# A change to a kernel

A Trainium2 kernel in Tile. Each change is traced through the code before it is run; then its result is given, and at the end why.

## The inputs

From the reference program:

~~~python
D_MODEL = 1024
BATCH = 1
SEQ = 256
DEPTH = 1
D_MIX = D_MODEL
ATTN_WIDTH = D_MIX // 2
CONV_WIDTH = D_MIX - ATTN_WIDTH
N_HEADS = 8
HEAD_DIM = ATTN_WIDTH // N_HEADS
CONV_KERNEL = 31
MOBA_BLOCK = 256
MOBA_TOPK = 3
Q_CHUNK = 64
ROPE_THETA = 10000.0
D_FF = -(-8 * D_MODEL // (3 * 256)) * 256
EPS = 1e-6
D_IN = 3 * ATTN_WIDTH + 2 * CONV_WIDTH
kernel_name = "hymba_conformer_moba_swiglu"
_drawn_inputs = setup_inputs
def setup_inputs(seed: int = 0) -> dict:
    key = jax.random.key(seed)
    ks = jax.random.split(key, 16)
    f32 = jnp.float32
    L = DEPTH
    def nrm(k, shape, scale):
        return jax.random.normal(k, shape, f32) * scale
    return {
        "x": jax.random.normal(ks[0], (BATCH, SEQ, D_MODEL), f32),
        "norm1_g": 1.0 + nrm(ks[1], (L, D_MODEL), 0.02),
        "w_in": nrm(ks[2], (L, D_MODEL, D_IN), D_MODEL ** -0.5),
        "glu_b": nrm(ks[3], (L, 2 * CONV_WIDTH), 0.02),
        "q_norm_g": 1.0 + nrm(ks[4], (L, HEAD_DIM), 0.02),
        "k_norm_g": 1.0 + nrm(ks[5], (L, HEAD_DIM), 0.02),
        "dw_w": nrm(ks[6], (L, CONV_KERNEL, CONV_WIDTH), CONV_KERNEL ** -0.5),
        "dw_b": nrm(ks[7], (L, CONV_WIDTH), 0.02),
        "conv_ln_g": 1.0 + nrm(ks[8], (L, CONV_WIDTH), 0.02),
        "conv_ln_b": nrm(ks[9], (L, CONV_WIDTH), 0.02),
        "w_out": nrm(ks[10], (L, D_MIX, D_MODEL), D_MIX ** -0.5),
        "norm2_g": 1.0 + nrm(ks[11], (L, D_MODEL), 0.02),
        "w_gate": nrm(ks[12], (L, D_MODEL, D_FF), D_MODEL ** -0.5),
        "w_up": nrm(ks[13], (L, D_MODEL, D_FF), D_MODEL ** -0.5),
        "w_down": nrm(ks[14], (L, D_FF, D_MODEL), D_FF ** -0.5),
    }
def setup_inputs(seed=0):
    import zlib
    import numpy as np
    out = dict(_drawn_inputs(seed))
    spreads = {}
    factors = {'norm1_g': 4.977,
     'glu_b': 6.43,
     'q_norm_g': 8.0,
     'k_norm_g': 8.0,
     'dw_b': 9.299,
     'conv_ln_g': 19.186,
     'conv_ln_b': 19.161,
     'norm2_g': 4.096}
    for name, (base, spread) in spreads.items():
        noise = np.random.default_rng([zlib.crc32(name.encode()), seed]).standard_normal(out[name].shape)
        drawn = base * np.exp(spread * noise) if base else spread * noise
        out[name] = __import__('jax').numpy.asarray(drawn.astype(out[name].dtype))
    for name, factor in factors.items():
        out[name] = (out[name] * factor).astype(out[name].dtype)
    return out
~~~

## The kernel

This version passes the check below.

~~~python
from contextlib import ExitStack
import numpy as np
import concourse.bass as bass
import concourse.tile as tile
from concourse import mybir
F32 = mybir.dt.float32
F32R = mybir.dt.float32r
I32 = mybir.dt.int32
BF16 = mybir.dt.bfloat16
AF = mybir.ActivationFunctionType
ALU = mybir.AluOpType
AX = mybir.AxisListType
P = 128
D = 1024
T = 256
NT = T // P
KT = D // P
W = 512
H = 8
HD = 64
FF = 2816
NF = FF // P
TAPS = 31
EPS = 1e-6
NB = 47
BW = 2048
PIECE = 1024
WRAP = 60
R3 = 2 * WRAP + 1
COLS = 2 * P + 2 * WRAP
WARM = 18
RAW = 4
WGT = 7
LEAD = 4
HEAD_EXP = 1
HF_WAIT = 3
LN_WAIT = 2
NORM_WAIT = 3
CG_STEP = 6
SQ_STEP = 10
SPECTRA = 21
PW_GAP = 3
K_GAP = 2
Q_GAP = 2
QT_WAIT = 2
KT_WAIT = 3
S_WAIT = 4
GLU0_WAIT = 3
L1 = 8
L2 = 28
W_FIRST = 1
SWAP = 31
SS_WAIT = 4
RES_WAIT = 0
TURN_WAIT = 2
EVICT = 1
LAST = 4
SUMS_WAIT = 6
WIDTHS = (W, W, W, T, W, W)
STARTS = (0, 512, 1024, 1536, 1792, 2304)
SHARED = (1, 2, 4, 5)
HOMES = ("big_h", "big_l", "side")
FIRST_TURN = 3
TURNS = "pppppppppspsppssspssppspssspsspsppspssspsspspspssspspssppppppp"
def _order():
    plain = [("g", 0, z, kh, a) for kh in range(2) for z in range(2) for a in range(2)]
    plain += [("h", 3, 0, kh, a) for kh in range(2) for a in range(2)]
    plain += [("f", f) for f in (*range(4), 12, 13, *range(4, 12), *range(14, NF))]
    units = {"p": iter(plain), "s": iter([("s", c, j) for c in SHARED for j in range(7)])}
    return [next(units[turn]) for turn in TURNS]
def _plan():
    base = 14
    block = {}
    for c, width in enumerate(WIDTHS):
        for z in range(2 if width == W else 1):
            for kh in range(2):
                block[c, z, kh] = base
                base += 1
    loads, sources, homes = list(range(2, 14)), [], {}
    for i in range(14):
        sources += [(i, 0, None, ()), (i, 1, None, (("load",),))]
    quarters = [[block[c, z, kh] for z in range(2) for kh in range(2)] for c in SHARED]
    for n, (b11, b21, b12, b22) in enumerate(quarters):
        for j, b in enumerate((b11, b12, b22)):
            homes[b] = HOMES[(n + j) % 3]
    for kind, *unit in _order():
        if kind != "s":
            i, a = (base + unit[0] // 2, unit[0] % 2) if kind == "f" else (block[tuple(unit[:3])], unit[3])
            if a == 0:
                loads.append(i)
            sources.append((i, a, None, (("load",),) if a else ()))
            continue
        c, j = unit
        n = SHARED.index(c)
        b11, b21, b12, b22 = quarters[n]
        after = (None,) * 4 if n + 1 == len(SHARED) else quarters[n + 1]
        i, add, more, then = ((b11, None, None, None), (b11, b12, (b12, b22), None), (b11, b22, (b11, b21), None),
                              (b21, None, None, "load"), (b12, None, None, after[0]), (b22, None, None, after[2]),
                              (b11, None, None, after[3]))[j]
        if i == b21:
            loads.append(i)
        for a in range(2):
            acts = (("add",) + more,) if more else ()
            if a and then is not None:
                acts += (("load",),) if then == "load" else (("home", then),)
            sources.append((i, a, add, acts))
    return loads, sources, homes, quarters[0]
def _round12(a):
    i = np.ascontiguousarray(a, np.float32).view(np.uint32).astype(np.uint64)
    i = (i + 0x7FF + ((i >> 12) & 1)) & ~np.uint64(0xFFF)
    return i.astype(np.uint32).view(np.float32)
def _parts(a):
    hi = _round12(a)
    return np.stack([hi, a - hi], 1)
def _constants():
    def odd(n, at):
        ang = np.pi * ((np.arange(n // 2)[None, :] * 2 + 1) * np.asarray(at)[:, None] % (2 * n)) / n
        return np.cos(ang), np.sin(ang)
    c, s = odd(T, np.arange(T))
    fwd = _parts(np.concatenate([c, -s], 1).astype(np.float32).reshape(NT, P, T).transpose(1, 0, 2))
    inv = np.zeros((3, P, T))
    inv[0], inv[1] = 2 / T * c.T, -2 / T * s.T
    wrapped = np.arange(TAPS - 1)
    c, s = (2 / WRAP * a.T for a in odd(WRAP, TAPS - 1 + wrapped))
    inv[2, :R3 - 1, :TAPS - 1] = np.concatenate([c, -c, -s, -s], 0)
    inv[2, R3 - 1, :P] = 1
    inv = _parts(inv.astype(np.float32).transpose(1, 0, 2))
    c, s = odd(WRAP, wrapped)
    ends = np.zeros((32, R3 - 1), np.float32)
    ends[32 - len(wrapped):] = np.concatenate([c, -s, c, -s], 1)
    hi = _round12(ends)
    ends = np.concatenate([hi, ends - hi, hi], 0)
    lag = TAPS - 1 - np.arange(TAPS)
    (c, s), (cw, sw) = odd(T, lag), odd(WRAP, lag)
    fw = np.concatenate([c, -s, cw, -sw, -sw, cw], 1).astype(np.float32)
    hi = _round12(fw)
    taps = np.zeros((96, COLS + P), np.float32)
    taps[0:TAPS, :COLS], taps[32:32 + TAPS, :COLS], taps[64:64 + TAPS, :COLS] = hi, hi, fw - hi
    taps[TAPS, COLS:] = taps[32 + TAPS, COLS:] = 1
    out = {"fwd": fwd, "inv": inv, "ends": ends, "taps": taps}
    freq = np.power(np.float32(10000.0), -np.arange(0, HD, 2, dtype=np.float32) / np.float32(HD)).astype(np.float32)
    ang = np.arange(T, dtype=np.float32)[:, None] * freq[None, :]
    cos, sin = np.cos(ang.astype(np.float64)), np.sin(ang.astype(np.float64))
    tab = np.concatenate([cos, cos, -sin, sin], 1).astype(np.float32)
    out["rope"] = np.ascontiguousarray(tab.reshape(NT, P, 2 * HD).transpose(1, 0, 2))
    q, k = np.arange(P)[:, None], np.arange(P)[None, :]
    tri = np.where(k <= q, 0.0, -1e30)
    out["mask"] = np.concatenate([tri, np.zeros((P, P)), tri], 1).astype(np.float32)
    out["ident"] = np.eye(P, dtype=np.float32)
    return out
def keep_order(nc, tc):
    info = lambda: mybir.DependencyInfo(mybir.DependencyClass.NoSync, mybir.DependencyReason.DATA)
    last = {}
    for ins in list(nc.cur_bb.bb.instructions):
        if not hasattr(ins, "engine") or type(ins).__name__.startswith("BassTile"):
            continue
        if ins.engine in last:
            tc.add_manual_dep(ins, last[ins.engine].name, info(), reason="order")
        last[ins.engine] = ins
def build(nc, tc, t):
    with ExitStack() as ctx:
        _build(nc, tc, t, ctx)
    keep_order(nc, tc)
def _build(nc, tc, t, ctx):
    pool = lambda name, bufs=1, **kw: ctx.enter_context(tc.tile_pool(name=name, bufs=bufs, **kw))
    const = pool("const")
    keep = pool("keep")
    raw = pool("raw", RAW)
    wgt = pool("wgt", WGT)
    psum = pool("psum", 1, space=bass.MemoryType.PSUM)
    early_ctx = ExitStack()
    early = early_ctx.enter_context(tc.tile_pool(name="early", bufs=1))
    def mm_bank(name, cols=512):
        return psum.tile([P, cols], F32, name=name, tag="mm", bufs=4)
    def t_bank(name, tag="t"):
        return psum.tile([P, 512], F32, name=name, tag=tag, bufs=2)
    def work(name, tag, bufs, shape=(P, W), dt=F32):
        return early.tile(list(shape), dt, name=name, tag=tag, bufs=bufs)
    def put(pl, name, shape, eng=nc.sync, **kw):
        tl = pl.tile(shape, F32, name="c_" + name, **kw)
        eng.dma_start(tl, t[name])
        return tl
    heads3 = lambda ap: ap.rearrange("p (h d) -> p h d", h=H)
    tasks = []
    now = [0]
    def spawn(gen, wait=0):
        tasks.append([now[0] + wait, gen])
    def step():
        for task in list(tasks):
            while task in tasks and task[0] <= now[0]:
                try:
                    task[0] = now[0] + next(task[1])
                except StopIteration:
                    tasks.remove(task)
        now[0] += 1
    blocks, pieces = {}, []
    loads, sources, homes, first_shared = _plan()
    def load(i):
        if i in homes:
            pl = late_pool[0] if homes[i] == "side" else keep
            r = pl.tile([P, BW], F32, name=f"raw{i}", tag=homes[i])
        else:
            r = raw.tile([P, BW], F32, name=f"raw{i}", tag="raw")
        nc.sync.dma_start(r, t["w"][i - 2])
        blocks[i] = r
    def load_next():
        if loads:
            load(loads.pop(0))
    def split(dst, src, eng):
        nc.scalar.activation(dst[0], src, AF.Copy)
        eng.tensor_tensor(dst[1], src, dst[0].bitcast(F32), op=ALU.subtract)
    def new_piece():
        j = len(pieces)
        pieces.append([wgt.tile([P, PIECE], F32R, name=f"w{s}{j}", tag="w" + s) for s in "hl"])
        return pieces[-1], j
    waiting = []
    late_pool = [None]
    cut = lambda a: slice(a * PIECE, (a + 1) * PIECE)
    def feed(upto):
        while len(pieces) <= min(upto + 1, len(sources) - 1):
            dst, j = new_piece()
            i, a, add, then = sources[j]
            src = blocks[i][:, cut(a)]
            if add is not None:
                nc.vector.tensor_tensor(src, src, blocks[add][:, cut(a)], op=ALU.add)
            nc.scalar.activation(dst[0], src, AF.Copy)
            waiting.append((dst, src, j))
        while waiting and waiting[0][2] <= upto:
            dst, src, j = waiting.pop(0)
            i, a, add, then = sources[j]
            nc.vector.tensor_tensor(dst[1], src, dst[0].bitcast(F32), op=ALU.subtract)
            for what, *args in then:
                if what == "load":
                    load_next()
                elif what == "home":
                    load(args[0])
                else:
                    to, more = args
                    nc.gpsimd.dma_start(blocks[to][:, cut(a)], t["w"][more - 2][:, cut(a)], accum_op=ALU.add)
    def wpart(j, a):
        return [p[:, a * W:(a + 1) * W] for p in pieces[j]]
    def wtile(col, width):
        j, c = divmod(col, PIECE)
        return [p[:, c:c + width] for p in pieces[j]]
    def mm3(out, lhs, rhs, start, stop):
        nc.tensor.matmul(out, lhs[0], rhs[0], start=start, stop=False)
        nc.tensor.matmul(out, lhs[0], rhs[1], start=False, stop=False)
        nc.tensor.matmul(out, lhs[1], rhs[0], start=False, stop=stop)
    def seed(y, v):
        nc.vector.tensor_scalar(y.bitcast(I32), v.bitcast(I32), -0.5, 0x5F3759DF, op0=ALU.mult, op1=ALU.add)
    def newton(y, v, a):
        for _ in range(3):
            nc.gpsimd.tensor_tensor(a, y, y, op=ALU.mult)
            nc.gpsimd.tensor_tensor(a, a, v, op=ALU.mult)
            nc.gpsimd.tensor_scalar(a, a, -0.5, 1.5, op0=ALU.mult, op1=ALU.add)
            nc.gpsimd.tensor_tensor(y, y, a, op=ALU.mult)
    def rsqrt(pl, v, n, name):
        y = pl.tile([P, n], F32, name=name)
        a = pl.tile([P, n], F32, name=name + "a")
        seed(y, v)
        for _ in range(3):
            nc.vector.scalar_tensor_tensor(a, y, -0.5, y, op0=ALU.mult, op1=ALU.mult)
            nc.vector.tensor_tensor(a, a, v, op=ALU.mult)
            nc.vector.scalar_tensor_tensor(y, a, 1.5, y, op0=ALU.add, op1=ALU.mult)
        return y
    zeros = const.tile([P, T], BF16, name="zeros")
    nc.vector.memset(zeros, 0.0)
    one = const.tile([P, 1], F32, name="one")
    nc.vector.memset(one, 1.0)
    table = const.tile([P, 1], F32, name="table")
    g1 = put(const, "g1", [P, KT], nc.scalar)
    nc.scalar.activation(table, one, AF.Sigmoid)
    xT, w0 = [], []
    for j in range(KT // 2):
        r = raw.tile([P, BW], F32, name=f"first{j}", tag="raw")
        for kt in range(2):
            row = r[:, kt * (W + T):(kt + 1) * (W + T)]
            nc.sync.dma_start(row, t["first"][2 * j + kt])
            w0.append(row[:, 0:W])
            xT.append(row[:, W:])
    warm = t_bank("warm")
    for _ in range(WARM):
        nc.tensor.matmul(warm[:, 0:T], zeros[:, 0:P], zeros, start=True, stop=True)
    xh = keep.tile([P, KT, T], F32R, name="xh", tag="big_h")
    xl = keep.tile([P, KT, T], F32R, name="xl", tag="big_l")
    def split_x(kt):
        nc.scalar.activation(xh[:, kt, :], xT[kt], AF.Copy, scale=g1[:, kt:kt + 1])
        yield
        nc.vector.scalar_tensor_tensor(xl[:, kt, :], xT[kt], g1[:, kt:kt + 1], xh[:, kt, :].bitcast(F32),
                                       op0=ALU.mult, op1=ALU.subtract)
        yield
    def split_w(dst, src):
        nc.scalar.activation(dst[0], src, AF.Copy)
        yield
        nc.vector.tensor_tensor(dst[1], src, dst[0].bitcast(F32), op=ALU.subtract)
        yield
    xtok = []
    def load_xtok(i):
        xtok.append(early.tile([P, D], F32, name=f"xtok{i}", tag=("hh", "hl")[i]))
        nc.sync.dma_start(xtok[i], t["xtok"][i])
    for kt in range(KT):
        if kt % 2 == 0:
            dst, _ = new_piece()
        sl = slice(kt % 2 * W, kt % 2 * W + W)
        both = [split_x(kt), split_w([p[:, sl] for p in dst], w0[kt])]
        if kt < W_FIRST:
            both.reverse()
        for _ in range(2):
            for s in both:
                next(s)
        if kt == 1:
            load_next()
            rope = put(early, "rope", [P, NT, 2 * HD])
            gqk = put(early, "gqk", [P, 2, 2 * HD])
        elif kt == 3:
            load_next()
            load_xtok(0)
        elif kt == 5:
            load_xtok(1)
            load_next()
    ident = put(const, "ident", [P, P])
    load_next()
    taps = put(early, "taps", [96, COLS + P], tag="Y", bufs=3)
    dwr = early.tile([96, W], F32, name="dwr", tag="Y", bufs=3)
    nc.sync.dma_start(dwr, t["dw_w"])
    mask = put(early, "mask", [P, 3 * P])
    G = {}
    spans = ((0, P), (P, P), (2 * P, R3 - 1))
    spl = (slice(0, P), slice(P, 3 * P))
    v = early.tile([P, NT + 2 * NT * H], F32, name="v")
    c = early.tile([P, NT + 2 * NT * H], F32, name="c")
    ca = early.tile([P, NT + 2 * NT * H], F32, name="ca")
    v1e = early.tile([P, NT], F32, name="v1e")
    nk = NT * H
    early_part, late_part = slice(0, nk + NT), slice(nk + NT, None)
    by_head = lambda a: {1: a[:, 0:nk].rearrange("p (i h) -> p i h", i=NT),
                         0: a[:, late_part].rearrange("p (i h) -> p i h", i=NT)}
    mq, cqk, rstd1 = by_head(v), by_head(c), c[:, nk:nk + NT]
    sums = early.tile([P, NT, 2], F32, name="sums1")
    cg = early.tile([P, 2, NT, 2 * HD], F32, name="cg")
    def tables_task():
        nc.vector.tensor_tensor(cg, rope[:, None].to_broadcast([P, 2, NT, 2 * HD]),
                                gqk[:, :, None, :].to_broadcast([P, 2, NT, 2 * HD]), op=ALU.mult)
        yield SQ_STEP - CG_STEP
        for i in range(NT):
            for a in range(2):
                sq = work(f"sqx{i}{a}", "sqx", 1)
                nc.scalar.activation(sq, xtok[i][:, a * W:(a + 1) * W], AF.Square, accum_out=sums[:, i, a:a + 1])
        x = v[:, nk:nk + NT]
        nc.gpsimd.tensor_tensor(x, sums[:, :, 0], sums[:, :, 1], op=ALU.add)
        nc.gpsimd.tensor_scalar(x, x, 1.0 / D, EPS, op0=ALU.mult, op1=ALU.add)
        nc.gpsimd.tensor_scalar(v1e, x, EPS, None, op0=ALU.mult)
        yield 2
        G["glub"] = put(early, "glub", [P, 2, W])
        G["cols"] = put(const, "cols", [P, 16])
    def spectra_task():
        tapr = G["tapr"] = early.tile([96, COLS + P], F32R, name="tapr")
        nc.scalar.activation(tapr, taps, AF.Copy)
        dws = G["dws"] = early.tile([96, W], F32R, name="dws")
        nc.scalar.activation(dws, dwr, AF.Copy)
        nc.vector.tensor_tensor(dws[32:64, :], dwr[32:64, :], dws[32:64, :].bitcast(F32), op=ALU.subtract)
        yield PW_GAP
        Ws = G["Ws"] = early.tile([P, 3, W], F32, name="Ws")
        for j, (o, n) in enumerate(spans):
            b = t_bank(f"pw{j}")
            nc.tensor.matmul(b[:n, :], tapr[:, o:o + n], dws, start=True, stop=True)
            nc.scalar.activation(Ws[:n, j, :], b[:n, :], AF.Copy)
            yield 1
    def rope_half(bank, z, i, name):
        hw = HD // 2
        p3 = heads3(bank)
        t1, t2 = (work(f"{name}t{a}{i}", "tmp", 6) for a in "12")
        t23 = heads3(t2)
        tab = lambda a, b: cg[:, z, i, None, a:b].to_broadcast([P, H, b - a])
        nc.vector.tensor_tensor(heads3(t1), p3, tab(0, HD), op=ALU.mult)
        nc.vector.tensor_tensor(t23[:, :, :hw], p3[:, :, hw:], tab(HD, HD + hw), op=ALU.mult)
        nc.vector.tensor_tensor(t23[:, :, hw:], p3[:, :, :hw], tab(HD + hw, 2 * HD), op=ALU.mult)
        sq = work(f"{name}sq{i}", "sq", 2)
        nc.scalar.activation(sq, bank, AF.Square)
        nc.vector.tensor_tensor(t1, t1, t2, op=ALU.add)
        return t1, lambda: nc.vector.tensor_reduce(mq[z][:, i, :], heads3(sq), axis=AX.X, op=ALU.add)
    def root(part):
        seed(c[:, part], v[:, part])
        newton(c[:, part], v[:, part], ca[:, part])
    def mean_square(z):
        for i in range(NT):
            nc.vector.tensor_scalar(mq[z][:, i, :], mq[z][:, i, :], 1.0 / HD, v1e[:, i:i + 1], op0=ALU.mult, op1=ALU.add)
    def k_task(banks):
        kr, totals = [], []
        for i in range(NT):
            t1, total = rope_half(banks[i], 1, i, "k")
            kr.append(t1)
            totals.append(total)
            yield K_GAP
        G["kr"] = kr
        for total in totals:
            total()
        mean_square(1)
        root(early_part)
    def transposed(rs, dst, name):
        for i in range(NT):
            b = t_bank(f"{name}T{i}").rearrange("p (a q) -> p a q", a=4)
            for a in range(4):
                nc.tensor.transpose(b[:, a, :], rs[i][:, a * P:(a + 1) * P], ident)
            nc.scalar.activation(dst[:, :, i * P:(i + 1) * P], b, AF.Copy)
            yield 1
    def first_norm():
        nc.vector.tensor_reduce(v[:, 0:NT], sums, axis=AX.X, op=ALU.add)
        nc.vector.tensor_scalar(v[:, 0:NT], v[:, 0:NT], 1.0 / D, EPS, op0=ALU.mult, op1=ALU.add)
        G["v1e"] = early.tile([P, NT], F32, name="v1e")
        nc.vector.tensor_scalar(G["v1e"], v[:, 0:NT], EPS, None, op0=ALU.mult)
    def q_task(banks):
        kqT = keep.tile([P, 2, 4, T], F32, name="kqT", tag="x2T")
        G["kT"], G["qT"] = kqT[:, 0], kqT[:, 1]
        qr, totals = [], []
        for i in range(NT):
            t1, total = rope_half(banks[i], 0, i, "q")
            totals.append(total)
            qr.append(t1)
            if i == 0:
                yield Q_GAP
        spawn(transposed(qr, G["qT"], "q"), QT_WAIT)
        yield 1
        for i in range(NT):
            r3 = heads3(G["kr"][i])
            nc.vector.tensor_tensor(r3, r3, cqk[1][:, i, :, None].to_broadcast([P, H, HD]), op=ALU.mult)
        spawn(transposed(G["kr"], G["kT"], "k"), KT_WAIT)
        yield 1
        for total in totals:
            total()
        mean_square(0)
        root(late_part)
        G["scq"] = early.tile([P, NT, H], F32, name="scq")
        nc.gpsimd.tensor_scalar(G["scq"], cqk[0], HD ** -0.5, None, op0=ALU.mult)
        for name, shape in (("fwd", [P, 2, NT, T]), ("ends", [96, R3 - 1]), ("inv", [P, 2, 3, T])):
            tl = early.tile(shape, F32R, name=name)
            nc.gpsimd.dma_start(tl, t[name])
            G[name] = tl if name == "ends" else (tl[:, 0], tl[:, 1])
        yield S_WAIT
        G["sums"] = early.tile([P, NT, H], F32, name="sums")
        G["pT"] = [None] * H
        for j in range(H // 2):
            spawn(pair_task(j), 3 * j)
    def pair_task(j):
        banks = [t_bank(f"S{2 * j + a}", "s") for a in range(2)]
        for out, q, k in ((slice(0, P), slice(0, P), slice(0, P)), (slice(P, 3 * P), slice(P, T), slice(0, T))):
            for a in range(2):
                rows = slice(a * HD, (a + 1) * HD)
                nc.tensor.matmul(banks[a][:, out], G["qT"][rows, j, q], G["kT"][rows, j, k], start=True, stop=True)
        for a in range(2):
            spawn(head_task(2 * j + a, banks[a], a), 1)
        yield 0
    def head_task(h, S, odd):
        sm = work(f"sm{h}", "sm", 3, shape=(P, 3 * P))
        mx = work(f"mx{h}", "mx", 4, shape=(P, NT))
        for i in range(NT):
            nc.vector.tensor_tensor_reduce(out=sm[:, spl[i]], in0=S[:, spl[i]], in1=mask[:, spl[i]], op0=ALU.add,
                                           op1=ALU.max, scale=1.0, scalar=-3e38, accum_out=mx[:, i:i + 1])
        bi = work(f"bi{h}", "bi", 4, shape=(P, NT))
        scq = G["scq"]
        nc.vector.scalar_tensor_tensor(bi, mx, -1.0, scq[:, :, h], op0=ALU.mult, op1=ALU.mult)
        yield HEAD_EXP + odd
        p = work(f"p{h}", "p", 3, shape=(P, 3 * P))
        s = G["sums"][:, :, h]
        for i in range(NT):
            nc.scalar.activation(p[:, spl[i]], sm[:, spl[i]], AF.Exp, bias=bi[:, i:i + 1], scale=scq[:, i, h:h + 1],
                                 accum_out=s[:, i:i + 1])
        if h == H - 1:
            nc.scalar.activation(table, one, AF.Silu)
        yield 1
        rec = work(f"rec{h}", "rec", 2, shape=(P, NT))
        nc.vector.reciprocal(rec, s)
        for i in range(NT):
            nc.vector.tensor_scalar(p[:, spl[i]], p[:, spl[i]], rec[:, i:i + 1], 1.0, op0=ALU.mult, op1=ALU.mult)
        yield 2
        b = t_bank(f"pT{h}")
        for a in range(3):
            nc.tensor.transpose(b[:, a * P:(a + 1) * P], p[:, a * P:(a + 1) * P], ident)
        G["pT"][h] = work(f"pTs{h}", f"pTs{h}", 1, shape=(P, 3 * P))
        nc.scalar.activation(G["pT"][h], b[:, 0:3 * P], AF.Copy)
    def gate_task(banks):
        G["sg"] = early.tile([P, NT, W], F32, name="sgt", tag="sg")
        us = []
        for i in range(NT):
            u = work(f"ug{i}", "tmp", 6)
            nc.vector.scalar_tensor_tensor(u, banks[i], rstd1[:, i:i + 1], G["glub"][:, 1, :], op0=ALU.mult, op1=ALU.add)
            us.append(u)
        yield 2
        for i in range(NT):
            nc.scalar.activation(G["sg"][:, i, :], us[i], AF.Sigmoid)
        nc.scalar.activation(table, one, AF.Exp)
    def conv_task(banks):
        hh = early.tile([P, NT, W], F32R, name="hh", tag="hh")
        hl = early.tile([P, NT, W], F32R, name="hl", tag="hl")
        us = []
        for i in range(NT):
            u = work(f"ua{i}", "tmp", 6)
            nc.vector.scalar_tensor_tensor(u, banks[i], rstd1[:, i:i + 1], G["glub"][:, 0, :], op0=ALU.mult, op1=ALU.add)
            nc.vector.tensor_tensor(u, u, G["sg"][:, i, :], op=ALU.mult)
            nc.scalar.activation(hh[:, i, :], u, AF.Copy)
            us.append(u)
            if i:
                nc.vector.tensor_tensor(hl[:, 0, :], us[0], hh[:, 0, :].bitcast(F32), op=ALU.subtract)
            yield 1
        nc.vector.tensor_tensor(hl[:, 1, :], us[1], hh[:, 1, :].bitcast(F32), op=ALU.subtract)
        tail = early.tile([96, W], F32R, name="tail")
        for a, part in enumerate((hh, hh, hl)):
            nc.gpsimd.dma_start(tail[32 * a:32 * a + 32, :], part[96:, 1, :])
        yield HF_WAIT
        fwd = G["fwd"]
        hf = []
        def spectrum(j):
            o, n = spans[j]
            b = t_bank(f"hf{j}", "s")
            for i in range(NT):
                mm3(b[:n, :], [f[:, i, o:o + n] for f in fwd], (hh[:, i, :], hl[:, i, :]), i == 0, i == NT - 1)
            hf.append(b)
        for j in range(2):
            spectrum(j)
            yield 1
        Ws = G["Ws"]
        Y = [work(f"Y{j}", "Y", 3) for j in range(3)]
        nc.sync.dma_start(Y[2][R3 - 1:R3, :], t["dw_b"])
        for j in range(2):
            pa, pb = (work(f"y{a}{j}", "tmp", 6) for a in "ab")
            nc.vector.tensor_tensor(pa, hf[0], Ws[:, j, :], op=ALU.mult)
            nc.vector.tensor_tensor(pb, hf[1], Ws[:, 1 - j, :], op=ALU.mult)
            nc.vector.tensor_tensor(Y[j], pa, pb, op=(ALU.subtract, ALU.add)[j])
        def third():
            b = t_bank("hf2")
            hf.append(b)
            nc.tensor.matmul(b[:R3 - 1, :], G["ends"], tail, start=True, stop=True)
            nc.vector.tensor_tensor(Y[2][:R3 - 1, :], hf[2][:R3 - 1, :], Ws[:R3 - 1, 2, :], op=ALU.mult)
        G["third"] = third
        while "vs" not in G:
            yield 1
        yh = early.tile([P, 3, W], F32R, name="yh", tag="hh")
        yl = early.tile([P, 3, W], F32R, name="yl", tag="hl")
        G["ys"] = [(yh[:n, j, :], yl[:n, j, :]) for j, n in enumerate((P, P, R3))]
        for j in range(3):
            n = P if j < 2 else R3
            split(G["ys"][j], Y[j][:n, :], nc.vector)
    def ln_task():
        inv = G["inv"]
        st = early.tile([P, NT, 6], F32, name="st")
        mv = early.tile([P, NT, 2], F32, name="mv")
        vv = early.tile([P, NT], F32, name="vv")
        cv = [t_bank(f"cv{i}", "s") for i in range(NT)]
        for j in range(2):
            mm3(cv[1], [m[:, j, P:] for m in inv], G["ys"][j], j == 0, False)
        nc.tensor.matmul(cv[1], G["tapr"][:, COLS:], G["dws"], start=False, stop=True)
        for j in range(3):
            mm3(cv[0], [m[:P if j < 2 else R3, j, :P] for m in inv], G["ys"][j], j == 0, j == 2)
        yield 1
        for i in (1, 0):
            nc.vector.bn_stats(st[:, i, :], cv[i])
            nc.vector.bn_aggr(mv[:, i, :], st[:, i, :])
        nc.vector.tensor_scalar(vv, mv[:, :, 1], EPS, None, op0=ALU.add)
        lr = rsqrt(early, vv, NT, "lr")
        nb = early.tile([P, NT], F32, name="nb")
        nc.vector.scalar_tensor_tensor(nb, mv[:, :, 0], -1.0, lr, op0=ALU.mult, op1=ALU.mult)
        yield 3
        yn = []
        for i in range(NT):
            y = work(f"yn{i}", "tmp", 6)
            nc.scalar.activation(y, cv[i], AF.Identity, bias=nb[:, i:i + 1], scale=lr[:, i:i + 1])
            yn.append(y)
        yield LN_WAIT
        cs = early.tile([P, 4, T], F32, name="cs", tag="sg")
        mixh, mixl = G["mix"]
        lng, lnb = G["cols"][:, 8:12], G["cols"][:, 12:16]
        for a2 in range(2):
            b = t_bank(f"cT{a2}").rearrange("p (a q) -> p a q", a=2)
            for a in range(2):
                for i in range(NT):
                    c = 2 * a2 + a
                    nc.tensor.transpose(b[:, a, i * P:(i + 1) * P], yn[i][:, c * P:(c + 1) * P], ident)
            for a in range(2):
                c = 2 * a2 + a
                nc.scalar.activation(cs[:, c, :], b[:, a, :], AF.Silu, scale=lng[:, c:c + 1], bias=lnb[:, c:c + 1])
            sl = slice(4 + 2 * a2, 6 + 2 * a2)
            split((mixh[:, sl, :], mixl[:, sl, :]), cs[:, 2 * a2:2 * a2 + 2, :], nc.vector)
    spawn(tables_task(), CG_STEP)
    spawn(spectra_task(), SPECTRA)
    after = (k_task, q_task, gate_task, conv_task, None)
    unit = 0
    for chunk in range(5):
        banks = [mm_bank(f"p{chunk}{i}") for i in range(NT)]
        for kt in range(KT):
            step()
            feed(unit // 2 + 1 if unit < L1 else (unit + 3) // 2 if unit < L2 else unit // 2 + 3)
            w = wtile(unit * W, W)
            unit += 1
            sls = [slice(i * P, (i + 1) * P) for i in range(NT)]
            order = [(i, a) for i in range(NT) for a in range(3)]
            if W_FIRST < unit <= SWAP:
                order = [(0, 0), (0, 2), (1, 0), (1, 2), (0, 1), (1, 1)]
            for i, a in order:
                nc.tensor.matmul(banks[i], (xh, xh, xl)[a][:, kt, sls[i]], w[a % 2], start=kt == 0 and a == 0,
                                 stop=kt == KT - 1 and a == 2 - (order[-1][1] == 1))
        if after[chunk]:
            spawn(after[chunk](banks))
    vs = G["vs"] = early.tile([P, NT, W], F32, name="vs", tag="sg")
    nc.scalar.activation(vs[:, 0, :], banks[0], AF.Copy, scale=rstd1[:, 0:1])
    nc.scalar.activation(vs[:, 1, :], banks[1], AF.Copy, scale=rstd1[:, 1:2])
    G["third"]()
    mix = G["mix"] = [keep.tile([P, KT, T], F32R, name="mix" + s, tag="big_" + s) for s in "hl"]
    O = [None, None]
    for pair in range(H // 2):
        step()
        if pair % 2 == 0:
            O[pair // 2] = mm_bank(f"O{pair // 2}").rearrange("p (a q) -> p a q", a=2)
        for i in range(NT):
            for odd in range(2):
                h = 2 * pair + odd
                o = O[pair // 2][odd * HD:(odd + 1) * HD, pair % 2, i * P:]
                nc.tensor.matmul(o, vs[:, i, h * HD:(h + 1) * HD], G["pT"][h][:, i * T:i * T + T - i * P],
                                 start=i == 0, stop=i == 1)
        if pair % 2:
            sl = slice(pair - 1, pair + 1)
            split([m[:, sl, :] for m in mix], O[pair // 2], nc.vector)
    spawn(ln_task())
    x2 = keep.tile([P, NT, D], F32, name="x2", tag="x2T")
    for i in range(NT):
        nc.sync.dma_start(x2[:, i, :], t["xtok"][i])
    ffn = {"r": None}
    tok = lambda i: slice(i * P, (i + 1) * P)
    ticks = [0]
    def product(bank, lhs, w, start, stop, on=False):
        for a, (l, r) in enumerate(((lhs[0], w[0]), (lhs[0], w[1]), (lhs[1], w[0]))):
            nc.tensor.matmul(bank, l, r, start=start and a == 0, stop=stop and a == 2, skip_group_check=on)
        ticks[0] += 1
        if ticks[0] % 2 == 0:
            step()
    po = {}
    sums2 = const.tile([P, NT, 2], F32, name="sums2")
    def residual_task(i, n):
        cols = slice(n * W, n * W + W)
        nc.vector.tensor_tensor(x2[:, i, cols], po[i, n], x2[:, i, cols], op=ALU.add)
        sq = ffn["late"].tile([P, W], F32, name=f"sq{i}{n}", tag="sum", bufs=4)
        nc.scalar.activation(sq, x2[:, i, cols], AF.Square, accum_out=sums2[:, i, n:n + 1])
        yield 0
    def turn_task(n):
        g2 = G["cols"][:, 0:8]
        turned = []
        for a2 in range(2):
            b = t_bank(f"x2T{n}{a2}").rearrange("p (a q) -> p a q", a=2)
            for a in range(2):
                k = 4 * n + 2 * a2 + a
                for i in range(NT):
                    nc.tensor.transpose(b[:, a, tok(i)], x2[:, i, k * P:(k + 1) * P], ident)
            for a in range(2):
                k = 4 * n + 2 * a2 + a
                nc.scalar.activation(ffn["h"][:, k, :], b[:, a, :], AF.Copy, scale=g2[:, k:k + 1])
                nc.vector.scalar_tensor_tensor(ffn["l"][:, k, :], b[:, a, :], g2[:, k:k + 1],
                                               ffn["h"][:, k, :].bitcast(F32), op0=ALU.mult, op1=ALU.subtract)
                turned.append((k, b[:, a, :]))
        for k, b in turned:
            nc.scalar.activation(ffn["full"][:, k, :], b, AF.Copy, scale=g2[:, k:k + 1])
        yield 0
    step()
    at = 20
    for k in range(4):
        feed(at + LEAD)
        for i in range(NT):
            for n in range(2):
                if k == 0:
                    po[i, n] = mm_bank(f"po{i}{n}")
                product(po[i, n], [m[:, k, tok(i)] for m in mix], wpart(at, n), k == 0, False)
        at += 1
    early_ctx.close()
    late = ffn["late"] = late_pool[0] = pool("late")
    xg = late.tile([P, 2, KT, T], F32R, name="g2")
    ffn["h"], ffn["l"] = xg[:, 0], xg[:, 1]
    ffn["full"] = late.tile([P, KT, T], F32, name="full", tag="side")
    for n in range(2):
        for i in range(NT):
            for k in range(4):
                if i == 0 and k % 2 == 0:
                    feed(at + k // 2 + LEAD)
                product(po[i, n], [m[:, 4 + k, tok(i)] for m in mix], wpart(at + k // 2, k % 2), False, k == 3)
            spawn(residual_task(i, n), RES_WAIT)
            if n and i == 0:
                spawn(turn_task(0))
        at += 2
    spawn(turn_task(1), TURN_WAIT)
    acts = late.tile([P, 2, NF, T], F32R, name="act")
    load(first_shared[0])
    load(first_shared[2])
    def norm2_task():
        v2 = late.tile([P, NT], F32, name="v2")
        nc.vector.tensor_tensor(v2, sums2[:, :, 0], sums2[:, :, 1], op=ALU.add)
        nc.vector.tensor_scalar(v2, v2, 1.0 / D, EPS, op0=ALU.mult, op1=ALU.add)
        ffn["r"] = rsqrt(late, v2, NT, "rstd2")
        yield 0
    def silu(name, src, i, width=W):
        s = late.tile([P, W], F32, name=name, tag="sf", bufs=3)
        nc.scalar.activation(s[:, :width], src, AF.Silu, scale=ffn["r"][:, i:i + 1])
        return s
    def turned(c, i, u, nf):
        b = t_bank(f"aT{c}{i}").rearrange("p (a q) -> p a q", a=4)
        for a in range(nf):
            nc.tensor.transpose(b[:, a, :], u[:, a * P:(a + 1) * P], ident)
        f0 = STARTS[c] // P
        hi, lo = (acts[:, z, f0:f0 + nf, tok(i)] for z in range(2))
        nc.scalar.activation(hi, b[:, 0:nf, :], AF.Copy)
        yield 1
        nc.vector.tensor_tensor(lo, b[:, 0:nf, :], hi.bitcast(F32), op=ALU.subtract)
    def times(c, i, src, s, width=W):
        u = late.tile([P, W], F32, name=f"ac{c}{i}", tag="ac", bufs=2)
        nc.vector.scalar_tensor_tensor(u[:, :width], src, ffn["r"][:, i:i + 1], s[:, :width],
                                       op0=ALU.mult, op1=ALU.mult)
        return u
    def gate2_task(c, banks, width):
        ffn["s", c] = [silu(f"sf{c}{i}", banks[i][:, :width], i, width) for i in range(NT)]
        yield 0
    def up2_task(c, banks, width):
        ups = []
        for i in range(NT):
            ups.append(times(c, i, banks[i][:, W - width:] if width < W else banks[i], ffn["s", c][i], width))
            yield 1
        yield 0 if c else FIRST_TURN
        for i in range(NT):
            yield from turned(c, i, ups[i], width // P)
    def part(name):
        return late.tile([P, W], F32, name=name, tag="sum", bufs=4)
    more = late.tile([P, 2, 2, 4, P], F32R, name="xs")
    spare = [acts[:, z, NF - 4:, :].rearrange("p f (b q) -> p (f b) q", b=2).rearrange("p (s k) q -> p s k q", s=2)
             for z in range(2)]
    xs = [[(spare[z], more[:, z])[j // 2][:, j % 2] for j in range(4)] for z in range(2)]
    def xsums_task():
        a = ffn["full"]
        A11, A12, A21, A22 = (a[:, 4 * kh:4 * kh + 4, tok(i)] for i in range(NT) for kh in range(2))
        s = [part(f"xs{j}").rearrange("p (k q) -> p k q", k=4) for j in range(4)]
        for j, (p, q, op) in enumerate(((A21, A22, ALU.subtract), (s[0], A11, ALU.subtract),
                                        (A11, A21, ALU.subtract), (A12, s[1], ALU.add))):
            nc.vector.tensor_tensor(s[j], p, q, op=op)
        load(first_shared[3])
        yield 1
        for j in range(4):
            nc.scalar.activation(xs[0][j], s[j], AF.Copy)
        yield 2
        for j in range(4):
            nc.vector.tensor_tensor(xs[1][j], s[j], xs[0][j].bitcast(F32), op=ALU.subtract)
            yield 1
    S = {}
    def copied(name, bank):
        S[name] = part(name)
        nc.scalar.activation(S[name], bank, AF.Copy)
        yield 0
    def gate_first(c, bank):
        g = part(f"c11{c}")
        nc.vector.tensor_tensor(g, bank, S["s1"], op=ALU.add)
        yield 1
        S["g0"] = silu(f"sg0{c}", g, 0)
    def up_first(c, V):
        u = part(f"c12{c}")
        nc.vector.tensor_tensor(u, V, S["s2"], op=ALU.subtract)
        u = times(c, 0, u, S["g0"])
        yield 2
        yield from turned(c, 0, u, 4)
    def up_second(c, bank):
        S["u1"] = part(f"c22{c}")
        nc.vector.tensor_tensor(S["u1"], S["s5"], bank, op=ALU.subtract)
        yield 0
    def gate_second(c, bank):
        g = silu(f"sg1{c}", bank, 1)
        yield 1
        u = times(c, 1, S["u1"], g)
        yield 2
        yield from turned(c, 1, u, 4)
    g = (ffn["h"], ffn["l"])
    block = lambda kh, i: [[z[:, 4 * kh + k, tok(i)] for z in g] for k in range(4)]
    xsum = lambda j: [[z[j][:, k, :] for z in xs] for k in range(4)]
    U, V, Wb, banks = {}, {}, {}, {}
    def plain_unit(c, z, kh, half):
        if kh == half == 0:
            banks[z] = [mm_bank(f"fg{c}{z}{i}") for i in range(NT)]
        for k in (2 * half, 2 * half + 1):
            for i in range(NT):
                product(banks[z][i], [a[:, 4 * kh + k, tok(i)] for a in g], wpart(at, k % 2),
                        kh == k == 0, kh == 1 and k == 3)
        if kh == half == 1:
            if WIDTHS[c] == W:
                spawn((gate2_task, up2_task)[z](c, banks[z], W), EVICT)
            else:
                spawn(gate2_task(c, banks[0], T), EVICT)
                spawn(up2_task(c, banks[0], T), EVICT + 1)
    def shared_unit(c, j):
        if j == 0:
            U[c], V[c] = (t_bank(f"{n}{c}", "s") for n in "UV")
        if j == 3:
            Wb[c] = t_bank(f"W{c}")
        lhs = (lambda: block(0, 0), lambda: xsum(0), lambda: xsum(1), lambda: block(1, 0), lambda: xsum(2),
               lambda: xsum(3), lambda: block(1, 1))[j]()
        bank = (U, V, U, Wb, U, V, U)[j][c]
        start = j in (0, 1, 3)
        for k in range(4):
            if k == 2:
                feed(at + 1 + LEAD)
            product(bank, lhs[k], wpart(at + k // 2, k % 2), start and k == 0, k == 3, not start)
        spawn((lambda: copied("s1", U[c]), lambda: copied("s5", V[c]), lambda: copied("s2", U[c]),
               lambda: gate_first(c, Wb[c]), lambda: up_second(c, U[c]), lambda: up_first(c, V[c]),
               lambda: gate_second(c, U[c]))[j](), EVICT)
    pd = {}
    def row(f, i, n, w):
        if f == 0:
            pd[i, n] = mm_bank(f"pd{i}{n}")
        product(pd[i, n], [acts[:, z, f, tok(i)] for z in range(2)], w, f == 0, f == NF - 1)
    spawn(norm2_task(), SS_WAIT)
    spawn(xsums_task(), SUMS_WAIT)
    last = {}
    for kind, *unit in _order():
        feed(at + LEAD)
        if kind in "gh":
            plain_unit(*unit)
        elif kind == "s":
            shared_unit(*unit)
            at += 1
        elif unit[0] < NF - LAST:
            for i in range(NT):
                for n in range(2):
                    row(unit[0], i, n, wpart(at, n))
        else:
            last[unit[0]] = at
        at += 1
    for i in range(NT):
        for n in range(2):
            for f in range(NF - LAST, NF):
                row(f, i, n, wpart(last[f], n))
            o = late.tile([P, W], F32, name=f"o{i}{n}", tag="sum", bufs=4)
            nc.vector.tensor_tensor(o, pd[i, n], x2[:, i, n * W:n * W + W], op=ALU.add)
            nc.sync.dma_start(t["out"][i][:, n * W:n * W + W], o)
def _layout(a):
    A = {k: np.asarray(v) for k, v in a.items()}
    x = A["x"][0]
    w_in = A["w_in"][0]
    chunks = [w_in[:, 512:1024], w_in[:, 0:512], w_in[:, 2048:2560], w_in[:, 1536:2048], w_in[:, 1024:1536]]
    parts = []
    for c in chunks:
        c = c.reshape(2, 4, P, W).transpose(0, 2, 1, 3)
        parts.append(c.reshape(2, P, BW))
    wo = A["w_out"][0].reshape(2, 4, P, 2, W)
    parts.append(wo[0].reshape(2, 2, P, D).transpose(0, 2, 1, 3).reshape(2, P, BW))
    parts.append(wo[1].transpose(2, 1, 0, 3).reshape(2, P, BW))
    gate, up = (A[n][0].reshape(2, 4, P, FF) for n in ("w_gate", "w_up"))
    cut = lambda w, kh, a, b: w[kh, :, :, a:b].transpose(1, 0, 2)
    for a, width in zip(STARTS, WIDTHS):
        if width == W:
            for w in (gate, up):
                for kh in range(2):
                    parts.append(cut(w, kh, a, a + W).reshape(1, P, BW))
        else:
            for kh in range(2):
                both = np.concatenate([cut(w, kh, a, a + width) for w in (gate, up)], 2)
                parts.append(both.reshape(1, P, BW))
    parts.append(A["w_down"][0].reshape(NF // 2, 2, P, D).transpose(0, 2, 1, 3).reshape(NF // 2, P, BW))
    colize = lambda v: v.reshape(-1, P).T
    rep = lambda v: np.broadcast_to(v, (P,) + v.shape)
    gqk = []
    for n in ("q_norm_g", "k_norm_g"):
        g = A[n][0]
        gqk.append(np.concatenate([g, g[32:], g[:32]]))
    return {
        "w": np.concatenate(parts, 0)[2:],
        "first": np.concatenate([w_in[:, 512:1024].reshape(KT, P, W), x.T.reshape(KT, P, T)], 2),
        "xtok": x.reshape(NT, P, D),
        "g1": colize(A["norm1_g"][0]),
        "cols": np.concatenate([colize(A["norm2_g"][0]), colize(A["conv_ln_g"][0]), colize(A["conv_ln_b"][0])], 1),
        "glub": rep(A["glu_b"][0].reshape(2, W)),
        "gqk": rep(np.stack(gqk)),
        "dw_w": np.tile(np.concatenate([A["dw_w"][0], A["dw_b"]], 0), (3, 1)),
        "dw_b": A["dw_b"],
    }
def kernel(**inputs):
    import concourse.bacc as _bacc
    from concourse.bass_utils import run_bass_kernel_spmd as _run
    arrays = {**_layout(inputs), **_constants()}
    nc = _bacc.Bacc("TRN2", target_bir_lowering=False, num_devices=1)
    arrays = {k: np.ascontiguousarray(v) for k, v in arrays.items()}
    t = {k: nc.dram_tensor(k, v.shape, mybir.dt.from_np(v.dtype), kind="ExternalInput").ap() for k, v in arrays.items()}
    t["out"] = nc.dram_tensor("out", (NT, P, D), F32, kind="ExternalOutput").ap()
    with tile.TileContext(nc) as tc:
        build(nc, tc, t)
    r = _run(nc, [arrays], core_ids=[0])
    o = np.asarray(r.results[0]["out"])
    return np.ascontiguousarray(o).reshape(1, T, D)
~~~

## The check

Each version is built for the chip and then run in the instruction-level simulator with its race detector on. The run must end, and the outputs must be finite and agree with the reference within bounds. A version can fail by a data race, a semaphore race, a deadlock, NaN or inf, wrong values, a read of memory that it has not written, or a refusal by the build. The simulator fills memory that was never written with NaN and refuses most reads of bytes that still belong to an earlier tile. Tile gives a tile its slot at its first write; tiles of one tag take their slots in the order in which the code first writes them, while other ready work may be reordered; a deadlock over slots is found when the kernel is built.

## Change 1, to the kernel above

~~~diff
--- before.py
+++ after.py
@@ -29,7 +29,7 @@
 R3 = 2 * WRAP + 1
 COLS = 2 * P + 2 * WRAP
 WARM = 18
-RAW = 4
+RAW = 3
 WGT = 7
 LEAD = 4
 HEAD_EXP = 1
~~~

### Trace

1. Hunk 1: `RAW = 4` becomes `RAW = 3`. It alters only `raw = pool("raw", RAW)`, the slot count of tag "raw". Tiles of that tag are `first0` to `first3` and every `raw{i}` whose block is not in `homes`. Each is [128, 2048] fp32, 8 KiB per partition. No shape, index, PSUM bank or operand changes, and SBUF use shrinks by 8 KiB per partition.

2. The opening loop runs `for j in range(KT // 2)`, four trips, each with `raw.tile([P, BW], F32, name=f"first{j}", tag="raw")` and two `nc.sync.dma_start(row, ...)`. With three slots, `first0`, `first1` and `first2` take slots at their first DMA. The DMA into `first3` needs a release of `first0`. Does that release depend on anything behind this DMA on the sync queue? `keep_order` chains every instruction to the previous one on its engine, so the program order binds. The readers of `first0` are `split_x` and `split_w` for kt = 0 and 1, on scalar and vector. They need `g1`, loaded by `put(const, "g1", [P, KT], nc.scalar)` on the scalar queue, and the tiles `xh`, `xl` and piece 0, all with free slots. `first0` is released after kt = 1, so `first3` loads then. No cycle here.

3. The sync queue continues with the loads. `loads` starts as `list(range(2, 14))`.
- kt = 1: `load_next()` loads raw2. It is the fifth tile and needs `first1` released (kt = 2, 3). Those splits read only `first1`, `g1`, `xh` and piece 1.
- kt = 3: raw3 needs `first2` released (kt = 4, 5).
- kt = 5: raw4 needs `first3` released (kt = 6, 7). `first3` was loaded earlier on the queue, and pieces 0 to 3 fit in `WGT = 7`.
- After the loop: `ident`, then `load_next()` loads raw5, which needs raw2 released.

With four slots raw5 took the slot of `first3`. With three it depends on the readers of block 2.

4. The readers of block 2 are in `feed`. `sources` holds two entries for each of blocks 0 to 13, so block 2 is pieces 4 and 5, and `pieces` has length 4 after the opening loop. `feed(upto)` issues the scalar copy for pieces up to `upto + 1` and the vector subtract for pieces up to `upto`. For unit < `L1` = 8, `upto = unit // 2 + 1`.
- unit 4: upto 3, copy of piece 4.
- unit 6: upto 4, copy of piece 5, subtract of piece 4.
- unit 8: `(unit + 3) // 2` = 5, subtract of piece 5, the last read of raw2.

5. What precedes that subtract on the vector engine, and does it need a DMA queued behind raw5? Behind raw5 on sync come `taps`, `dwr` and `mask`. `step()` runs before `feed` with `now` equal to the unit. At now = 6 `tables_task` writes `cg` from `rope` and `gqk`, both loaded before raw3. At now = 8 `k_task` runs `rope_half` on `banks[0]` of chunk 0, which needs pieces 0 to 3 only, plus the scalar `Square`. `spectra_task`, the first reader of `taps` and `dwr`, starts at now = 21. `mask` is first read in `head_task`, later still. So raw2 is released at unit 8 without any of them, and raw5 loads.

6. Steady state. For blocks 2 to 10, the `("load",)` action fires after the subtract of the second piece of block i and loads block i + 4, since raw2 to raw5 were issued ahead. With three slots, raw(i+4) needs raw(i+1) released, which happens two pieces later in program order. Every sync DMA behind raw(i+4) is held until then. The question is whether a consumer of such a DMA sits on scalar or vector before the subtract that frees raw(i+1).

7. First trip. At unit 8 raw6 is issued and needs raw3 released, the subtract of piece 7, at `(unit + 3) // 2` = 7, unit 11. At now = 10 `tables_task` squares `xtok`, loaded before raw4, and yields 2. At now = 12 `glub` and `cols` are put on sync behind raw6. Their first use is `gate_task` at now = 24. By then the queue ahead needs only the release at unit 11, which closes this trip.

8. Middle trips. raw7 is issued at unit 11 and needs piece 9, unit 15. That load is in `feed` at unit 11, so `glub` at now = 12 also stands behind raw7; step 7 is corrected to unit 15, still before 24. raw8 goes at unit 15 (freed at 19), raw9 at 19 (23), raw10 at 23 (27). From unit 28, `unit // 2 + 3` gives 17 at unit 28 and 29, and piece 17 loads raw12 at unit 28, while upto 15 at unit 27 loads raw11. raw11 needs raw8 (piece 17, unit 28), raw12 needs raw9 (piece 19, unit 32), and raw13 is issued at unit 32, needing raw10 (piece 21, unit 36).

9. In `conv_task`, spawned for now = 32: yields 1, 1, then `HF_WAIT` 3, then 1, 1 place `nc.sync.dma_start(Y[2][R3 - 1:R3, :], t["dw_b"])` at now = 39. At unit 36 piece 21 loaded block 14, which needs raw11 released, pieces 22 and 23. The copy of 23 and subtract of 22 come at unit 38. The subtract of piece 23 needs upto 23, first reached by `feed(at + LEAD)` = `feed(24)` in the output projection. So the `dw_b` DMA stands behind raw14, which waits for that subtract.

10. Before `feed(24)` the vector engine runs `G["third"]()`, which writes `Y[2][:R3 - 1, :]`, and at the first `step()` of the pair loop `split(G["ys"][2], Y[2][:R3, :], nc.vector)` reads row 120, written by the `dw_b` DMA. Block 14 is chunk 0, not in `SHARED`, so it uses tag "raw". The cycle is: vector split, `dw_b` DMA, raw14 DMA, release of raw11, vector subtract of piece 23, behind the split. The `x2` loads are held the same way. With four slots raw14 needed raw10, already released.

11. The cycle in step 10 follows from `keep_order` on every schedule. Slots hand over under Tile's releases, so no race or stale read comes first. The forecast is a deadlock over "raw" slots, found at build.

Verdict before the run: it deadlocks (chance of passing: 4 in 100).

### Result

The version deadlocked.

~~~text
DeadlockException: Deadlock detected!
Tile raw14_819 (needed by I-820, InstDMACopy from kernel.py::204) is waiting for a slot of tag 'raw' of pool 'raw' (bufs=3); all of that tag's slots are held by raw11_583, raw12_618, raw13_717.
If the tiles on a line above must be live at the same time, raise bufs= for their tag or give some of them another tag.
  line 883, in kernel: with tile.TileContext(nc) as tc:
~~~

## Trying a fix

Step 10 found this fault: `raw14_819`, the DMA I-820, waits while `raw11_583`, `raw12_618` and `raw13_717` hold all three slots. The `dw_b` DMA must leave the sync queue; the gpsimd queue already carries the `tail` loads of `conv_task`. `RAW = 3` stays.

~~~diff
--- before.py
+++ after.py
@@ -521,5 +521,5 @@
         Ws = G["Ws"]
         Y = [work(f"Y{j}", "Y", 3) for j in range(3)]
-        nc.sync.dma_start(Y[2][R3 - 1:R3, :], t["dw_b"])
+        nc.gpsimd.dma_start(Y[2][R3 - 1:R3, :], t["dw_b"])
         for j in range(2):
             pa, pb = (work(f"y{a}{j}", "tmp", 6) for a in "ab")
~~~

Row 120 of `Y[2]` no longer waits for raw14, so the split runs, piece 23 is subtracted and raw11 is released. The `x2` loads are needed only after `feed(24)`. No space is added. The remaining risk is a home load of a shared block, queued on sync behind a raw load whose slot is freed too late; the order near the third and fourth shared groups is tight. Chance of passing: 82 in 100.

The patched version passed the check.

The run confirms that the `dw_b` DMA closed the cycle: moving it alone, with `RAW = 3` kept, lets the build and the simulation finish; the patched version was not run on a chip. The patch cures the fault and gives up no part of the change. The word "must" in the fix says too much: on the sync queue, but placed before the raw14 load, the `dw_b` DMA would not wait behind that load either. That form was not run. The order on gpsimd now holds this DMA behind that queue's earlier work. The home loads, named as a risk, closed no cycle, and the `x2` loads needed no move.

## Why change 1 failed

The deciding rule comes from `keep_order`: a DMA that waits for a slot holds every later instruction on its issuing engine, whatever tiles that later instruction needs. Before the change a fourth slot protected these lines: raw14 needed only raw10, whose last read, the subtract of piece 21, comes just before the load in the code, so the `dw_b` DMA behind it could go.

On a chip. The build stops while the instructions are being ordered, so no program exists and nothing reaches a chip.

The trace in hindsight. The forecast of a deadlock was right, by the real cause. Steps 9 and 10 decided it, and the pass of the patched version, which moves only the `dw_b` DMA, bears out the edge through that DMA, which the message does not name. Step 3 holds: with four slots raw2 to raw5 follow `first0` to `first3`, so raw5 takes the slot of `first3`. Step 7 says falsely that the queue ahead of `glub` needs only the release at unit 11. Step 8 corrects this: raw7 stands ahead of it too and waits until unit 15, still before `gate_task` at now = 24. Step 10's aside on the `x2` loads is true of the queue, but their readers come after `feed(24)`, so they add no second cycle.

To carry over. When a tag's bufs drops below the number of loads issued ahead and each engine is chained in program order, find for every load the instructions that free its slot. Then check whether anything queued behind that load feeds work that one of those instructions must wait for, either because it stands earlier on the same engine or through a chain over other engines.
